# Per-head copies of the initial normalizer state and the convolution taps in spare PSUM columns, used by the vector engine's decode multiplies

A Trainium2 kernel in raw Bass, reviewed for correctness before it was run.

## The reference

~~~python
import math
import jax, jax.numpy as jnp
from jax import lax
import numpy as np
D_MODEL = 2048
BATCH = 1
SEQ = 256
DEPTH = 1
DEC_BATCH = 8
DEC_SEQ = 4
PAST_LEN = 2048
PAGE_SIZE = 128
D_MIX = D_MODEL
D_MLSTM = D_MIX // 2
N_HEADS = 4
HEAD_DIM = D_MLSTM // N_HEADS
D_CONV = D_MIX - D_MLSTM
CONV_WIDTH = 31
D_FF = 5632
CHUNK = 64
EPS = 1e-6
FFN_RES = 0.5
D_IN = 4 * D_MLSTM + 2 * D_CONV + 2 * N_HEADS
kernel_name = "hymba_mlstm_conformerconv_macaron_step"
def rmsnorm(x, g):
    xf = x.astype(jnp.float32)
    y = xf * lax.rsqrt(jnp.mean(xf * xf, axis=-1, keepdims=True) + EPS)
    return (y * g.astype(jnp.float32)).astype(x.dtype)
def layernorm(x, g, b):
    xf = x.astype(jnp.float32)
    mu = jnp.mean(xf, axis=-1, keepdims=True)
    var = jnp.mean(jnp.square(xf - mu), axis=-1, keepdims=True)
    y = (xf - mu) * lax.rsqrt(var + EPS)
    return (y * g.astype(jnp.float32) + b.astype(jnp.float32)).astype(x.dtype)
def swiglu(x, w_gate, w_up, w_down):
    return (jax.nn.silu(x @ w_gate) * (x @ w_up)) @ w_down
def mlstm_chunkwise(q, k, v, ig, lf, C0, n0, m0):
    B, T, H, Dh = q.shape
    L = math.gcd(T, CHUNK)
    nc = T // L
    def to_chunks(a):
        return jnp.moveaxis(a.reshape((B, nc, L) + a.shape[2:]), 1, 0)
    mask = jnp.tril(jnp.ones((L, L), dtype=bool))
    def step(carry, inp):
        C, n, m = carry
        qc, kc, vc, igc, lfc = inp
        bt = jnp.cumsum(lfc, axis=1).transpose(0, 2, 1)
        it = igc.transpose(0, 2, 1)
        D = bt[..., :, None] - bt[..., None, :] + it[..., None, :]
        D = jnp.where(mask, D, -jnp.inf)
        inter = bt + m[..., None]
        m_t = jnp.maximum(inter, jnp.max(D, axis=-1))
        w_intra = jnp.exp(D - m_t[..., None])
        w_inter = jnp.exp(inter - m_t)
        s = jnp.einsum('blhd,bshd->bhls', qc, kc) * w_intra
        num = (jnp.einsum('bhls,bshd->blhd', s, vc)
               + jnp.einsum('blhd,bhde->blhe', qc, C) * w_inter.transpose(0, 2, 1)[..., None])
        den = jnp.sum(s, axis=-1) + jnp.einsum('blhd,bhd->bhl', qc, n) * w_inter
        denom = jnp.maximum(jnp.abs(den), jnp.exp(-m_t))
        h = num / denom.transpose(0, 2, 1)[..., None]
        m_new = m_t[..., -1]
        g_state = jnp.exp(bt[..., -1] + m - m_new)
        g_keys = jnp.exp(bt[..., -1:] - bt + it - m_new[..., None])
        C_new = g_state[..., None, None] * C + jnp.einsum('bhs,bshd,bshe->bhde', g_keys, kc, vc)
        n_new = g_state[..., None] * n + jnp.einsum('bhs,bshd->bhd', g_keys, kc)
        return (C_new, n_new, m_new), h
    xs = (to_chunks(q), to_chunks(k), to_chunks(v), to_chunks(ig), to_chunks(lf))
    (C, n, m), hs = lax.scan(step, (C0, n0, m0), xs)
    h = jnp.moveaxis(hs, 0, 1).reshape(B, T, H, Dh)
    return h, C, n, m
def conformer_conv(a, b, conv_state, w_dw, b_dw, g_ln, b_ln):
    u = a * jax.nn.sigmoid(b)
    up = jnp.concatenate([conv_state.astype(u.dtype), u], axis=1)
    y = lax.conv_general_dilated(up, w_dw[:, None, :].astype(u.dtype), window_strides=(1,),
                                 padding='VALID', dimension_numbers=('NWC', 'WIO', 'NWC'),
                                 feature_group_count=D_CONV) + b_dw
    y = jax.nn.silu(layernorm(y, g_ln, b_ln))
    return y, up[:, -(CONV_WIDTH - 1):, :]
def layer(x, C0, n0, m0, conv0, p):
    B, T, _ = x.shape
    x = x + FFN_RES * rmsnorm(swiglu(rmsnorm(x, p['g_ffn1_pre']), p['w_ffn1_gate'], p['w_ffn1_up'],
                                     p['w_ffn1_down']), p['g_ffn1_post'])
    h = rmsnorm(x, p['g_mix_pre'])
    proj = h @ p['w_in']
    sizes = [D_MLSTM] * 4 + [D_CONV] * 2 + [N_HEADS] * 2
    cuts = np.cumsum(sizes)[:-1].tolist()
    q, k, v, o, ga, gb, ig, fg = jnp.split(proj, cuts, axis=-1)
    f32 = jnp.float32
    qh = q.astype(f32).reshape(B, T, N_HEADS, HEAD_DIM)
    kh = k.astype(f32).reshape(B, T, N_HEADS, HEAD_DIM) * (HEAD_DIM ** -0.5)
    vh = v.astype(f32).reshape(B, T, N_HEADS, HEAD_DIM)
    i_pre = ig.astype(f32) + p['b_igate'].astype(f32)
    log_f = jax.nn.log_sigmoid(fg.astype(f32) + p['b_fgate'].astype(f32))
    hm, C, n, m = mlstm_chunkwise(qh, kh, vh, i_pre, log_f, C0.astype(f32), n0.astype(f32), m0.astype(f32))
    hm = (jax.nn.sigmoid(o.astype(f32)) * hm.reshape(B, T, D_MLSTM)).astype(x.dtype)
    hc, conv_new = conformer_conv(ga, gb, conv0, p['w_dw'], p['b_dw'], p['g_conv_ln'], p['b_conv_ln'])
    mix = jnp.concatenate([hm, hc.astype(x.dtype)], axis=-1) @ p['w_out']
    x = x + rmsnorm(mix, p['g_mix_post'])
    x = x + FFN_RES * rmsnorm(swiglu(rmsnorm(x, p['g_ffn2_pre']), p['w_ffn2_gate'], p['w_ffn2_up'],
                                     p['w_ffn2_down']), p['g_ffn2_post'])
    return x, C, n, m, conv_new
def setup_inputs(seed: int = 0) -> dict:
    key = jax.random.key(seed)
    ks = iter(jax.random.split(key, 40))
    nrm = lambda shape, s: jax.random.normal(next(ks), shape, jnp.float32) * s
    gain = lambda shape: 1.0 + nrm(shape, 0.05)
    Lr = DEPTH
    b_f = jnp.broadcast_to(jnp.linspace(3.0, 6.0, N_HEADS, dtype=jnp.float32), (Lr, N_HEADS)) + nrm((Lr, N_HEADS), 0.01)
    return {
        "x_prompt": nrm((BATCH, SEQ, D_MODEL), 1.0),
        "x_sample": nrm((DEC_BATCH, DEC_SEQ, D_MODEL), 1.0),
        "state_mlstm_C": nrm((Lr, DEC_BATCH, N_HEADS, HEAD_DIM, HEAD_DIM), 0.1),
        "state_mlstm_n": nrm((Lr, DEC_BATCH, N_HEADS, HEAD_DIM), 0.1),
        "state_mlstm_m": nrm((Lr, DEC_BATCH, N_HEADS), 1.0),
        "state_conv": nrm((Lr, DEC_BATCH, CONV_WIDTH - 1, D_CONV), 0.5),
        "g_ffn1_pre": gain((Lr, D_MODEL)),
        "w_ffn1_gate": nrm((Lr, D_MODEL, D_FF), D_MODEL ** -0.5),
        "w_ffn1_up": nrm((Lr, D_MODEL, D_FF), D_MODEL ** -0.5),
        "w_ffn1_down": nrm((Lr, D_FF, D_MODEL), D_FF ** -0.5),
        "g_ffn1_post": gain((Lr, D_MODEL)),
        "g_mix_pre": gain((Lr, D_MODEL)),
        "w_in": nrm((Lr, D_MODEL, D_IN), D_MODEL ** -0.5),
        "b_igate": nrm((Lr, N_HEADS), 0.1),
        "b_fgate": b_f,
        "w_dw": nrm((Lr, CONV_WIDTH, D_CONV), CONV_WIDTH ** -0.5),
        "b_dw": nrm((Lr, D_CONV), 0.02),
        "g_conv_ln": gain((Lr, D_CONV)),
        "b_conv_ln": nrm((Lr, D_CONV), 0.02),
        "w_out": nrm((Lr, D_MIX, D_MODEL), D_MIX ** -0.5),
        "g_mix_post": gain((Lr, D_MODEL)),
        "g_ffn2_pre": gain((Lr, D_MODEL)),
        "w_ffn2_gate": nrm((Lr, D_MODEL, D_FF), D_MODEL ** -0.5),
        "w_ffn2_up": nrm((Lr, D_MODEL, D_FF), D_MODEL ** -0.5),
        "w_ffn2_down": nrm((Lr, D_FF, D_MODEL), D_FF ** -0.5),
        "g_ffn2_post": gain((Lr, D_MODEL)),
    }
def reference(x_prompt, x_sample, state_mlstm_C, state_mlstm_n, state_mlstm_m, state_conv,
              g_ffn1_pre, w_ffn1_gate, w_ffn1_up, w_ffn1_down, g_ffn1_post,
              g_mix_pre, w_in, b_igate, b_fgate, w_dw, b_dw, g_conv_ln, b_conv_ln, w_out, g_mix_post,
              g_ffn2_pre, w_ffn2_gate, w_ffn2_up, w_ffn2_down, g_ffn2_post):
    sdt = state_mlstm_C.dtype
    Bp = x_prompt.shape[0]
    xp, xs = x_prompt, x_sample
    Cp_l, np_l, mp_l, cp_l = [], [], [], []
    Cs_l, ns_l, ms_l, cs_l = [], [], [], []
    for l in range(DEPTH):
        p = {
            'g_ffn1_pre': g_ffn1_pre[l], 'w_ffn1_gate': w_ffn1_gate[l], 'w_ffn1_up': w_ffn1_up[l],
            'w_ffn1_down': w_ffn1_down[l], 'g_ffn1_post': g_ffn1_post[l],
            'g_mix_pre': g_mix_pre[l], 'w_in': w_in[l], 'b_igate': b_igate[l], 'b_fgate': b_fgate[l],
            'w_dw': w_dw[l], 'b_dw': b_dw[l], 'g_conv_ln': g_conv_ln[l], 'b_conv_ln': b_conv_ln[l],
            'w_out': w_out[l], 'g_mix_post': g_mix_post[l],
            'g_ffn2_pre': g_ffn2_pre[l], 'w_ffn2_gate': w_ffn2_gate[l], 'w_ffn2_up': w_ffn2_up[l],
            'w_ffn2_down': w_ffn2_down[l], 'g_ffn2_post': g_ffn2_post[l],
        }
        C0 = jnp.zeros((Bp, N_HEADS, HEAD_DIM, HEAD_DIM), jnp.float32)
        n0 = jnp.zeros((Bp, N_HEADS, HEAD_DIM), jnp.float32)
        m0 = jnp.zeros((Bp, N_HEADS), jnp.float32)
        conv0 = jnp.zeros((Bp, CONV_WIDTH - 1, D_CONV), xp.dtype)
        xp, Cp, npp, mp, cp = layer(xp, C0, n0, m0, conv0, p)
        xs, Cs, ns, ms, cs = layer(xs, state_mlstm_C[l], state_mlstm_n[l], state_mlstm_m[l], state_conv[l], p)
        Cp_l.append(Cp.astype(sdt)); np_l.append(npp.astype(sdt)); mp_l.append(mp.astype(sdt)); cp_l.append(cp.astype(sdt))
        Cs_l.append(Cs.astype(sdt)); ns_l.append(ns.astype(sdt)); ms_l.append(ms.astype(sdt)); cs_l.append(cs.astype(sdt))
    return (xp, xs,
            jnp.stack(Cp_l), jnp.stack(np_l), jnp.stack(mp_l), jnp.stack(cp_l),
            jnp.stack(Cs_l), jnp.stack(ns_l), jnp.stack(ms_l), jnp.stack(cs_l))
_drawn_inputs = setup_inputs
def setup_inputs(seed=0):
    import zlib
    import numpy as np
    out = dict(_drawn_inputs(seed))
    spreads = {}
    factors = {'b_dw': 3.473, 'b_conv_ln': 7.614, 'g_ffn2_post': 3.455}
    for name, (base, spread) in spreads.items():
        noise = np.random.default_rng([zlib.crc32(name.encode()), seed]).standard_normal(out[name].shape)
        drawn = base * np.exp(spread * noise) if base else spread * noise
        out[name] = __import__('jax').numpy.asarray(drawn.astype(out[name].dtype))
    for name, factor in factors.items():
        out[name] = (out[name] * factor).astype(out[name].dtype)
    return out
~~~

## The kernel before

This version passed the check below.

Parts that the change does not touch are left out, as marked.

~~~python
from contextlib import ExitStack
import concourse.bass as bass
import concourse.mybir as mybir
import numpy as np
F32 = mybir.dt.float32
F32R = mybir.dt.float32r
ALU = mybir.AluOpType
ACT = mybir.ActivationFunctionType
AX_X = mybir.AxisListType.X
P = 128
D_MODEL = 2048
D_FF = 5632
SEQ = 256
NB, NT = 8, 4
NS = NB * NT
TOK = SEQ + NS
H, DH = 4, 256
DC = DH // P
D_MLSTM = H * DH
D_CONV = D_MODEL - D_MLSTM
TAPS = 31
HIST = TAPS - 1
EPS = 1e-6
XC = D_MODEL // P
CC = D_CONV // P
CH = 8
SLOTS = 4
PIECE = CH * P
HALF = PIECE // 2
FF_HALVES = (24, 20)
HEAD_TILES = 12
LOOK = 3
SQ_BUFS = 2
START_SPLITS = {2: 3, 3: 5, 4: 7, 5: 8, 6: 10, 7: 11, 8: 13, 9: 14}
X_GROUPS = ((0, 1), (1, 2), (2, 3), (3, 4), (4, 5), (5, 7), (7, 9), (9, 12), (12, 16))
NEXT_SPLITS = {4: 5, 5: 8, 6: 10, 7: 12, 8: 14, 9: 15}
NEXT_LOW = {4: 7, 5: 9, 6: 11, 7: 13, 8: 15, 9: 16, 10: 16, 11: 16}
LAST_GROUPS = ((0, 2), (2, 4), (4, 6), (6, 8), (8, 10), (10, 11))
LAST_POOL = ((11, 12), (12, 14), (14, 16))
LAST_BANK = 5
LATE_BANK = (7, 6, 5, 7)
BLOCKS = (0, P, TOK - P)
FIRST = 5
UP_PIECES = [2 * n * XC // CH for n in FF_HALVES]
DOWN_PIECES = [XC * n // CH for n in FF_HALVES]
FFN_PIECES = sum(UP_PIECES) + sum(DOWN_PIECES)
FFN_TILES = sum(2 * n + XC for n in FF_HALVES)
EARLY_P, EARLY_T = FFN_PIECES, FFN_TILES
HEAD_P, HEAD_T = EARLY_P + XC // CH, EARLY_T + 1
OUT_P, OUT_T = EARLY_P + H * HEAD_TILES * XC // CH, EARLY_T + H * HEAD_TILES
FFN2_P, FFN2_T = OUT_P + XC * XC // CH, OUT_T + XC
PIECES = FFN2_P + FFN_PIECES
GAINS = ("g_ffn1_pre", "g_ffn1_post", "g_mix_pre", "g_mix_post", "g_ffn2_pre", "g_ffn2_post")
V_TAP = len(GAINS) * XC
V_BDW = V_TAP + CC * TAPS
V_GLN = V_BDW + CC
V_BLN = V_GLN + CC
VEC = V_BLN + CC
R_BM, R_EM, R_WI, R_GK, ROWS = 0, TOK, 2 * TOK, 2 * TOK + NS, 3 * TOK + NS
PADT = 1 + SEQ + NB * (1 + NT)
UP_W = HIST + SEQ + NB * (HIST + NT)
DEC_AT = HIST + SEQ
DEC_W = HIST + NT
NEW_C = UP_W - SEQ
MIX = OUT_P - HEAD_P
CONV_AT = (0, 18, 42, 66)
KEYS_AT = (8, 30, 54, 78)
GATE_O_AT = (26, 50, 74, 90)
EARLY = (1, "a0")
GATE_M = 32
TAP_PAIRS = (4, 3, 3, 4)
TAPS_FROM = (13, 10, 10, 10)
LATE = (2, 0, 0, 3)
QUERY_AT = ((16, 4), (14, 1), (14, 1), (16, 1))
ATTEND_AT = ((17, 5), (15, 5), (15, 5), (17, 5))
MIX_FROM = (FIRST - 1) * XC // CH
DVE_LO = {h + k for h in KEYS_AT[1:3] for k in (12, 13, 14, 20, 21)} | {h + k for h in KEYS_AT[:1] for k in (18, 20)} | {MIX + k for k in (-9, -6, -5, -4, -1, 0, 1, 2, 4)}
Q_GROUP = 4
# ... lines 79 to 89 left out
TILE_KINDS = tile_kinds()
def tile_of(h, kind):
    return EARLY_T if (h, kind) == EARLY else HEAD_T + TILE_KINDS.index((h, kind))
SPARE_BANK = {4: 5, 5: 6, 6: 7, 7: 4, EARLY_T: 5, tile_of(0, "k0"): 6, tile_of(0, "k1"): 7,
# ... lines 94 to 118 left out
def hybrid_layer_kernel(nc, stream, x_in, vecs, gate_w, gate_vec, c_in, n_in, conv_in,
                        y_out, cp_out, np_out, cs_out, ns_out, m_out, conv_out):
    with ExitStack() as ctx:
        def sb(name, shape, dt=F32):
            return ctx.enter_context(nc.sbuf_tensor(name, shape, dt))
        def sem(name):
            return ctx.enter_context(nc.semaphore(name))
# ... lines 126 to 152 left out
        row_copy = nc.dram_tensor("row_copy", [H, ROWS], F32, kind="Internal").ap()
        turned_v = nc.dram_tensor("turned_v", [SEQ // NS, NS, DC, H, P // NS, NS], F32, kind="Internal").ap()
        turned_k = nc.dram_tensor("turned_k", [SEQ // NS, NS, DC, H, P // NS, NS], F32, kind="Internal").ap()
# ... lines 156 to 168 left out
        C = place("C", [P, NB, DC, DH])
# ... lines 170 to 196 left out
        prod_at = arena[0]
        prod = place("prod", [P, NT, NB, TAPS])
        lnb = place("lnb", [P, 7, TOK], F32, upad_at)
        assert upad_at + 4 * 7 * TOK <= arena[0]
# ... lines 201 to 203 left out
        assert prod_at + 4 * (R_GK + SEQ + P) <= arena[0]
        n0 = place("n0", [P, H, DC, NB])
        nns = place("nns", [P, H, DC, NB])
        nnp = place("nnp", [P, H, DC])
        nred = place("nred", [P, DC, NB])
        ntmp = place("ntmp", [P, DC, NB])
        mask = place("mask", [P, NB])
        qwn = place("qwn", [P, DC, NS])
        cap = place("cap", [P, NS])
        turn = place("turn", [P, 2])
        sel = place("sel", [P, NS + H])
        gv = place("gv", [H, 2 + NB])
        mout = place("mout", [H, 1 + NB])
        assert arena[0] <= nc.sbuf_usable_end, (arena, nc.sbuf_usable_end)
        rowc, rowg = both[0:H, :], both[NS:NS + H, :]
        def squares(h):
            flat = prod[:, :, :, :].rearrange("p t b k -> p (t b k)") if h < H - 1 else bc[:, 0, :]
            return flat[:, 0:DC * SEQ].rearrange("p (c s) -> p c s", c=DC)
        key_squares = qkvo[:, 2, :, :].rearrange("p c t -> p (c t)")[:, 0:DC * SEQ].rearrange("p (c s) -> p c s", c=DC)
        ysum = rpost
        own = bass.AP(ident, 0, [[P, P], [Q_GROUP * NT, NB // Q_GROUP], [NS + NT, Q_GROUP], [1, NT]])
        qct = sq[:, :, :].rearrange("p a t -> p (a t)")[:, 0:DH]
        kv4 = cpr[:, :, :].rearrange("p c e -> p (c e)").rearrange("p (a c m) -> p a c m", a=2, c=DC)
        psum = ctx.enter_context(nc.psum_tensor("bank", [P, 8, 512], F32))
        bank = [psum[:, i, :] for i in range(8)]
        landed = [sem(f"piece_landed{s}") for s in range(SLOTS)]
        x_landed = [sem(f"x_landed{n}") for n in range(len(X_GROUPS))]
        half_landed, half_hi, half_lo = sem("half_landed"), sem("half_hi"), sem("half_lo")
        gain_landed, first_landed, first_hi, first_lo = (sem("gain_landed"), sem("first_landed"), sem("first_hi"),
                                                         sem("first_lo"))
        vec_landed, small_landed = sem("vec_landed"), sem("small_landed")
        gates_landed, gates_scaled = sem("gates_landed"), sem("gates_scaled")
        sel_zero, sel_ready = sem("sel_zero"), sem("sel_ready")
        gates_part, gates_kept, gates_done, gates_read = (sem("gates_part"), sem("gates_kept"), sem("gates_done"),
                                                          sem("gates_read"))
        hi_ready = sem("hi_ready")
        lo_ready = [sem(f"lo_ready{s}") for s in range(SLOTS)]
        piece_done = sem("piece_done")
        tile_evicted = sem("tile_evicted")
        consts_ready = sem("consts_ready")
        x_hi, x_ready, x_new = sem("x_hi"), sem("x_ready"), sem("x_new")
        sq_ready, ssq_added, ssq_clear, sq_rest = sem("sq_ready"), sem("ssq_added"), sem("ssq_clear"), sem("sq_rest")
        xsq_ready, xsq_sum, t_ready = sem("xsq_ready"), sem("xsq_sum"), sem("t_ready")
        norm_sum, norm_sd = sem("norm_sum"), sem("norm_sd")
        norm_fac, norm_row, rstd_ready, rpost_ready = (sem("norm_fac"), sem("norm_row"), sem("rstd_ready"),
                                                       sem("rpost_ready"))
        y_scaled, y_new, y_pool, pool_t = sem("y_scaled"), sem("y_new"), sem("y_pool"), sem("pool_t")
# ... lines 251 to 262 left out
        tr_done, dec_hi, dec_lo, vm_ready, tr_evicted = (sem("tr_done"), sem("dec_hi"), sem("dec_lo"),
                                                         sem("vm_ready"), sem("tr_evicted"))
        kv4_ready = sem("kv4_ready")
        qw_ready, den_ready = sem("qw_ready"), sem("den_ready")
        qc_done, qc_evicted, cu_done, cu_evicted = (sem("qc_done"), sem("qc_evicted"), sem("cu_done"),
                                                    sem("cu_evicted"))
        sc_done, st_ready, num_done, rden_ready, ro_ready = (sem("sc_done"), sem("st_ready"), sem("num_done"),
                                                             sem("rden_ready"), sem("ro_ready"))
        osig_ready, hm_ready, hm_hi, mix_ready, kg_ready = (
            sem("osig_ready"), sem("hm_ready"), sem("hm_hi"), sem("mix_ready"), sem("kg_ready"))
        c_landed, out_stored, small_stored = sem("c_landed"), sem("out_stored"), sem("small_stored")
        m_stored, conv_stored, cs_stored, cp_stored = (sem("m_stored"), sem("conv_stored"), sem("cs_stored"),
                                                       sem("cp_stored"))
        ln_sum, ln_cent, ln_sq, ln_pair, ln_sqsum = (sem("ln_sum"), sem("ln_cent"), sem("ln_sq"), sem("ln_pair"),
                                                     sem("ln_sqsum"))
        ln_var, ln_sd, ln_t, ln_sig, ln_silu, ln_hi, conv_ready = (
            sem("ln_var"), sem("ln_sd"), sem("ln_t"), sem("ln_sig"), sem("ln_silu"), sem("ln_hi"), sem("conv_ready"))
        out0_done = sem("out0_done")
        old_first, y_second, x_first, x_second = (sem("old_first"), sem("y_second"), sem("x_first"),
                                                  sem("x_second"))
        nn_ready = sem("nn_ready")
        cap_ready, cap_added = sem("cap_ready"), sem("cap_added")
        turn_ready, sums_ready = sem("turn_ready"), sem("sums_ready")
        v_turned, v_stored, v_landed = sem("v_turned"), sem("v_stored"), sem("v_landed")
        k_turned, k_stored, late_landed = sem("k_turned"), sem("k_stored"), sem("late_landed")
        late_done, late_copied = sem("late_done"), sem("late_copied")
        block = ctx.enter_context(nc.Block())
        def gain(name, c):
            k = GAINS.index(name) * XC + c
            return vec[:, k:k + 1]
        def padded(row, k):
            if k == 0:
                return row[:, 1:1 + SEQ]
            return row[:, 1 + SEQ:PADT].rearrange("h (b t) -> h b t", b=NB)[:, :, 1:1 + NT]
        def resets(row):
            return row[:, 1 + SEQ:PADT].rearrange("h (b t) -> h b t", b=NB)[:, :, 0:1]
        def compact(row, k):
            if k == 0:
                return row[:, 0:SEQ]
            return row[:, SEQ:TOK].rearrange("h (b t) -> h b t", b=NB)
        def four(ap):
            return ap.unsqueeze(2).broadcast_to([P, DC, P // NS, NS])
        g_f, g_az, g_e, g_arg, g_wi = (gt[:, k, :] for k in range(5))
        def conv_a(h, j):
# ... lines 307 to 316 left out
        def _(sp):
            def x_group(n):
                a, b = X_GROUPS[n]
                sp.dma_start(x[:, a:b, :], x_in[:, a:b, :]).then_inc(x_landed[n], 16)
            sp.dma_start(vec[:, 0:XC], vecs[:, 0:XC]).then_inc(gain_landed, 16)
            sp.dma_start(raw[:, 0, 0:FIRST * P], stream[0][:, 0:FIRST * P]).then_inc(first_landed, 16)
            x_group(1)
# ... lines 324 to 331 left out
            for s in range(SLOTS):
                x_group(5 + s)
                sp.wait_ge(lo_ready[s], 1)
                sp.dma_start(raw[:, s, :], stream[SLOTS + s]).then_inc(landed[s], 16)
            sp.dma_start(vec[:, XC:VEC], vecs[:, XC:VEC]).then_inc(vec_landed, 16)
            sp.dma_start(gwt[:, :, :], gate_w).then_inc(gates_landed, 16)
            with sp.Fori(2, PIECES // SLOTS) as m:
# ... lines 339 to 368 left out
        def _(pe):
# ... lines 370 to 558 left out
            def query_memory(h):
                pe.wait_ge(c_landed, 16 * (h + 1))
                pe.wait_ge(qw_ready, h + 1)
                pe.wait_ge(tap_chain, 2 * TAPS * (h + 1))
                if h == H - 1:
                    pe.wait_ge(ln_t, CC)
# ... lines 565 to 579 left out
            def attend(h):
# ... lines 581 to 583 left out
                if h:
                    pe.wait_ge(mix_ready, 2 * h)
                for e in range(DC):
                    out = bank[5 + e]
# ... lines 588 to 673 left out
            for n in range(4 * early):
# ... lines 675 to 678 left out
                if j == 0:
                    piece_start(OUT_P + p, 0, None)
                    pe.wait_ge(mix_ready, early)
                last = multiply(OUT_T + q, OUT_P + p, j, k, mh, ml, k == 0, False)
                if j == CH - 1:
# ... lines 684 to 696 left out
            piece_start(OUT_P + 7, 0, None)
            pe.wait_ge(mix_ready, 2 * H)
            for q in range(4):
                for n in range(DC):
# ... lines 701 to 725 left out
        def _(act):
            def split_hi(g, per=0, i=None):
# ... lines 728 to 730 left out
                if g >= SLOTS or i is not None:
                    act.wait_ge(piece_done, at(g - 3, per, i))
                act.activation(whi[:, g % SLOTS, :], raw[:, g % SLOTS, :], ACT.Copy).then_inc(hi_ready, 1)
            def load_table(k, func):
                act.activation(warm[:, k:k + 1], ones[:, 0:1], func)
# ... lines 736 to 743 left out
            def early_operands(pre, post):
                act.activation(scr[:, 0, :], x[:, 0, :], ACT.Copy, scale=gain(pre, 0)).then_inc(old_first, 1)
                act.activation(y[:, 1, :], y[:, 1, :], ACT.Copy, scale=gain(post, 1)).then_inc(y_second, 1)
            def x_operands(g, pre, stage, splits):
                n_new, n_x = (XC - 2) * stage, XC * (stage + 1)
                act.wait_ge(norm_row, 2 * stage + 2)
                act.activation(rpost[:, :], bank[5][:, 0:TOK], ACT.Copy).then_inc(rpost_ready, 1)
                for c in range(1, XC):
                    for p in splits:
                        if splits[p] == c:
                            split_hi(g + p)
                    if c == 1:
                        act.wait_ge(x_ready, n_x + 1)
                        act.activation(x[:, 0, :], bank[6][:, 0:TOK], ACT.Copy).then_inc(x_first, 1)
                        act.wait_ge(x_second, stage + 1)
                        act.wait_ge(x_hi, n_x + 1)
                    else:
                        act.wait_ge(x_new, n_new + c - 1)
                    act.activation(xh[:, c, :], x[:, c, :], ACT.Copy, scale=gain(pre, c)).then_inc(x_hi, 1)
                    act.activation(y[:, c, :], x[:, c, :], ACT.Square).then_inc(xsq_ready, 1)
                    if c == 1:
                        act.wait_ge(x_first, stage + 1)
                        act.activation(y[:, 0, :], x[:, 0, :], ACT.Square).then_inc(xsq_ready, 1)
            def first_operands():
# ... lines 768 to 770 left out
                def high(c):
                    group = [a <= c < b for a, b in X_GROUPS].index(True)
                    act.wait_ge(x_landed[group], 16)
                    act.activation(xh[:, c, :], x[:, c, :], ACT.Copy, scale=gain("g_ffn1_pre", c)).then_inc(x_hi, 1)
                def square(c):
                    act.activation(y[:, c, :], x[:, c, :], ACT.Square).then_inc(xsq_ready, 1)
                act.wait_ge(first_landed, 16)
                act.activation(whi[:, 0, 0:FIRST * P], raw[:, 0, 0:FIRST * P], ACT.Copy).then_inc(first_hi, 1)
                act.wait_ge(gain_landed, 16)
                act.wait_ge(x_hi, 1)
                high(1)
                act.wait_ge(landed[0], 16)
                act.activation(whi[:, 0, FIRST * P:PIECE], raw[:, 0, FIRST * P:PIECE], ACT.Copy).then_inc(hi_ready, 1)
                act.wait_ge(half_landed, 16)
                act.activation(whi[:, 1, 0:HALF], raw[:, 1, 0:HALF], ACT.Copy).then_inc(half_hi, 1)
                act.wait_ge(landed[1], 16)
                act.activation(whi[:, 1, HALF:PIECE], raw[:, 1, HALF:PIECE], ACT.Copy).then_inc(hi_ready, 1)
                for c in range(2, XC):
                    for p in START_SPLITS:
# ... lines 790 to 796 left out
            def ffn(g, T, f_from, sq_from, norm_at):
                for half, n in enumerate(FF_HALVES):
                    def gate_up(i, T, f, k, before, after):
# ... lines 800 to 807 left out
                        act.wait_ge(h_f32, at(f + 1, 2, i))
                        act.activation(hh[:, k, :], scr[:, 4, :], ACT.Copy).then_inc(h_hi, 1)
                    if half == 0:
                        load_table(norm_at, ACT.Sqrt)
# ... lines 812 to 843 left out
            def down_body(g, T, tiles, n, per, i, half, sq_from, d0, norm_at):
                t = 0
                for p in range(per):
                    split_hi(g + p + LOOK, per, i)
                    if (p + 1) * CH >= (t + 1) * n:
                        if half == 1:
# ... lines 850 to 868 left out
                            elif c == XC - 1:
                                act.activation(y[:, c, :], src, ACT.Copy).then_inc(tile_evicted, 1)
                        t += 1
            first_operands()
# ... lines 873 to 885 left out
            def gate_rows():
# ... lines 887 to 891 left out
                act.activation(rowg[:, SEQ:SEQ + P].rearrange("h (j i) -> h j i", i=NS),
                               g_arg[:, 0:NS].unsqueeze(1).broadcast_to([H, P // NS, NS]), ACT.Exp).then_inc(rows_ready, 1)
                act.activation(rows[:, R_WI:R_GK], g_wi[:, 0:NS], ACT.Exp).then_inc(rows_ready, 1)
                act.wait_ge(rows_ready, 5)
# ... lines 896 to 918 left out
            def spread_rows(h):
                act.dma_start(bc[:, h % 2, :], row_copy[h:h + 1, :].broadcast_to([P, ROWS])).then_inc(bc_landed[h % 2], 16)
            def head_part(h, k):
                if k == 6 and h:
# ... lines 923 to 944 left out
                if k == 8:
                    act.wait_ge(tile_evicted, tile_of(h, "v1") + 1)
                    for n in range(2):
                        last = act.activation(kv4[:, n, :, :].rearrange("p c (j t) -> p c j t", j=P // NS),
                                              four(qkvo[:, 1 + n, :, SEQ:TOK]), ACT.Copy)
                    last.then_inc(kv4_ready, 1)
                if k == 10:
# ... lines 952 to 955 left out
                    if h:
                        act.wait_ge(qc_evicted, h)
                    act.activation(vs[:, :], bank[7][:, 0:DH], ACT.Copy, scale=turn[:, 1:2])
                    act.activation(v4[:, :], bank[7][:, 0:DH], ACT.Copy, scale=col[:, 5, h:h + 1])
                    act.activation(k4[:, :], bank[7][:, DH:2 * DH], ACT.Copy).then_inc(dec_hi, 1)
                if k == 10:
                    act.wait_ge(v_turned, h + 1)
                    store_squares(turned_v, h, squares(h), v_stored)
                if k == 12:
                    act.wait_ge(v_stored, 64 * (h + 1))
                    if h:
                        act.wait_ge(num_done, 3 * h)
                    for t in range(2):
                        half = turned_v[4 * t:4 * t + 4, :, :, h, :, :].rearrange("j b c i a -> (j b) c (i a)")
                        act.dma_start(vtok[:, t, :].rearrange("p (c e) -> p c e", c=DC), half).then_inc(v_landed, 16)
                if k == 19:
                    act.wait_ge(k_turned, h + 1)
                    store_squares(turned_k, h, key_squares, k_stored)
                if k in (12, 13):
                    act.wait_ge(dec_lo, h + 1)
                    act.wait_ge(mask_ready, 1)
                    for b in range(4 * (k - 12), 4 * (k - 11)):
                        act.activation(vm[:, b, :], v4[:, :].bitcast(F32), ACT.Copy, scale=mask[:, b:b + 1])\
                           .then_inc(vm_ready, 1)
                if k == 20 + LATE[h]:
                    act.wait_ge(cu_evicted, NB * (h + 1))
                    act.dma_start(cs_out[h], C[:, :, :, :]).then_inc(cs_stored, 16)
            def gate_part(h, o):
                if o in (2, 4):
                    e = o // 2 - 1
                    act.wait_ge(tile_evicted, tile_of(h, f"o{e}") + 1)
                    if h:
                        act.wait_ge(hm_ready, 2 * h)
                    elif e == 0:
                        act.wait_ge(u_ready, 3)
                    act.activation(qkvo[:, 3, e, :], scr[:, 3, :], ACT.Sigmoid).then_inc(osig_ready, 1)
                if o in ((7, 7) if h == H - 1 else (5, 7)):
                    for e in (0, 1) if h == H - 1 else ((o - 5) // 2,):
                        act.wait_ge(hm_ready, 2 * h + e + 1)
                        act.activation(mh[:, h * DC + e, :], bank[5 + e][:, 0:TOK], ACT.Copy).then_inc(hm_hi, 1)
            def ln_part(p):
                if p == MIX - 6:
                    act.wait_ge(conv_stored, 16 * H)
                    act.wait_ge(u_ready, 2 * H)
                    act.wait_ge(ln_cent, 1)
                    act.activation(lnb[:, 0:4, :], yc[:, 0:4, :], ACT.Square).then_inc(ln_sq, 1)
# ... lines 1002 to 1007 left out
                if p in (MIX - 2, MIX - 1):
                    for c in range(4 * (p - MIX + 2), 4 * (p - MIX + 3)):
                        act.wait_ge(ln_t, c + 1)
                        out = lnb[:, c, :] if c < 7 else scr[:, 0, :]
                        act.activation(out, yc[:, c, :], ACT.Sigmoid, bias=vec[:, V_BLN + c:V_BLN + c + 1])\
                           .then_inc(ln_sig, 1)
                if p in (MIX + 1, MIX + 2):
                    n = p - MIX - 1
                    act.wait_ge(piece_done, OUT_P)
                    act.wait_ge(ln_silu, 4 * (n + 1))
                    act.activation(xh[:, 4 * n:4 * n + 4, :], yc[:, 4 * n:4 * n + 4, :], ACT.Copy).then_inc(ln_hi, 1)
            for p in range(MIX_FROM, MIX + 8):
                split_hi(HEAD_P + p + LOOK)
                if p == MIX_FROM:
                    load_table(2, ACT.Sqrt)
                    act.wait_ge(gates_part, 1)
                    act.activation(scr[:, 4, :], bank[7][:, 0:TOK], ACT.Copy).then_inc(gates_kept, 1)
                    pre_root(2)
                    load_table(7, ACT.Exp)
# ... lines 1027 to 1039 left out
            def out_squares(t, first, i):
                act.wait_ge(tile_evicted, at(OUT_T + t + 1, 4, i))
                act.wait_ge(ssq_added, at(SQ_BUFS + XC - 1 + t - 1, 4, i))
                if first:
                    act.wait_ge(mix_ready, 2 * H)
                act.activation(sq[:, t % 2, :], y[:, at(t, 4, i), :], ACT.Square).then_inc(sq_ready, 1)
            for t in range(4):
# ... lines 1047 to 1062 left out
            last_squares(last)
            act.activation(y[:, XC - 1, :], last, ACT.Copy).then_inc(tile_evicted, 1)
            post_root(3, 1.0)
            x_operands(FFN2_P, "g_ffn2_pre", 1, NEXT_SPLITS)
# ... lines 1067 to 1077 left out
            act.wait_ge(norm_row, 6)
            act.activation(rpost[:, :], bank[5][:, 0:TOK], ACT.Copy).then_inc(rpost_ready, 1)
            for h in range(H):
                store_memory(h)
        @block.vector
        def _(dve):
# ... lines 1084 to 1130 left out
            def residual(g, stage, T, post, pre):
# ... lines 1132 to 1134 left out
                dve.scalar_tensor_tensor(out=t, in0=y[:, 0, :], scalar=gain(post, 0), in1=bank[4][:, 0:TOK],
                                         op0=ALU.mult, op1=ALU.mult).then_inc(t_ready, 1)
                dve.wait_ge(t_ready, n_t + 1)
                dve.wait_ge(old_first, stage + 1)
                dve.scalar_tensor_tensor(out=xh[:, 0, :], in0=t, scalar=gain(pre, 0), in1=scr[:, 0, :],
                                         op0=ALU.mult, op1=ALU.add).then_inc(x_hi, 1)
                dve.wait_ge(x_hi, n_x + 1)
                dve.tensor_tensor(t, t, x[:, 0, :], ALU.add).then_inc(t_ready, 1)
                dve.wait_ge(t_ready, n_t + 2)
                dve.scalar_tensor_tensor(out=xl[:, 0, :], in0=t, scalar=gain(pre, 0), in1=xh[:, 0, :].bitcast(F32),
                                         op0=ALU.mult, op1=ALU.subtract).then_inc(x_ready, 1)
                for m, c in enumerate(range(2, XC)):
# ... lines 1147 to 1156 left out
                    dve.scalar_tensor_tensor(out=t, in0=y[:, c, :], scalar=gain(post, c), in1=bank[4][:, 0:TOK],
                                             op0=ALU.mult, op1=ALU.mult).then_inc(t_ready, 1)
                    dve.wait_ge(t_ready, n_t + m + 3)
                    dve.tensor_tensor(x[:, c, :], t, x[:, c, :], ALU.add).then_inc(x_new, 1)
                    x_lo(pre, c - 1, n_x)
# ... lines 1162 to 1249 left out
            def evict(p):
                h, kind = TILE_KINDS[p // 2 - 1]
                T = HEAD_T + p // 2 - 1
# ... lines 1253 to 1284 left out
            m0 = gv[:, 2:2 + NB].rearrange("h (b t) -> h b t", t=1)
            dve.wait_ge(small_landed, 32)
            dve.wait_ge(pads_ready, 2)
            dve.tensor_copy(resets(igp), m0)
# ... lines 1289 to 1331 left out
            dve.tensor_tensor(g_arg[:, 0:NS].rearrange("h (b t) -> h b t", b=NB), compact(rowc, 1),
                              bm_dec[:, :, NT - 1:NT].broadcast_to([H, NB, NT]), ALU.add)
            dve.tensor_tensor(g_wi[:, 0:NS].rearrange("h (b t) -> h b t", b=NB), bm_dec,
                              m0.broadcast_to([H, NB, NT]), ALU.add).then_inc(args_ready, 1)
            dve.tensor_copy(mout[:, 0:1], mrun[:, SEQ:SEQ + 1])
            dve.tensor_copy(mout[:, 1:1 + NB].rearrange("h (b t) -> h b t", t=1),
                            padded(mrun, 1)[:, :, NT - 1:NT]).then_inc(m_ready, 1)
            dve.wait_ge(cap_ready, 1)
            dve.tensor_reduce(ntmp[:, 0, :].rearrange("p (r j) -> p r j", j=Q_GROUP), own, AX_X, ALU.add)
            link(dve.tensor_reduce(turn[:, 1:2], cap[:, :], AX_X, ALU.max))
            dve.tensor_reduce(turn[:, 0:1], ntmp[:, 0, :], AX_X, ALU.add).then_inc(turn_ready, 1)
            dve.tensor_scalar(turn[:, 1:2], turn[:, 1:2], 0.0, None, ALU.is_ge).then_inc(turn_ready, 1)
            def tap(h, j, k):
                n = 2 * TAPS * h + 2 * k + j
                w = vec[:, V_TAP + (2 * h + j) * TAPS + k:V_TAP + (2 * h + j) * TAPS + k + 1]
                acc = bank[4][:, j * SEQ:(j + 1) * SEQ]
                out = acc if k < TAPS - 1 else yc[:, 2 * h + j, 0:SEQ]
                if k == 0:
                    b = vec[:, V_BDW + 2 * h + j:V_BDW + 2 * h + j + 1]
                    ins = dve.tensor_scalar(out, up_prompt(j, SEQ), w, b, ALU.mult, ALU.add)
                else:
                    dve.wait_ge(tap_chain, n - 1)
                    ins = dve.scalar_tensor_tensor(out=out, in0=up_prompt(j, SEQ, k), scalar=w, in1=acc,
                                                   op0=ALU.mult, op1=ALU.add)
                ins.then_inc(tap_chain, 1)
            def conv_decode(h):
                dve.wait_ge(v_stored, 64 * min(h + 1, H - 1))
                for j in range(2):
                    n = 2 * h + j
                    if n:
                        dve.wait_ge(red_ready, n)
                    windows = bass.AP(upad, j * UP_W + DEC_AT, [[2 * UP_W, P], [1, NT], [DEC_W, NB], [1, TAPS]])
                    taps = bass.AP(vec, V_TAP + n * TAPS, [[VEC, P], [0, NT], [0, NB], [1, TAPS]])
                    dve.tensor_tensor(prod[:, :, :, :], windows, taps, ALU.mult).then_inc(prod_ready, 1)
                    dve.wait_ge(prod_ready, n + 1)
                    y_dec = yc[:, n, SEQ:TOK].rearrange("p (b t) -> p t b", t=NT)
                    dve.tensor_reduce(y_dec, prod[:, :, :, :], AX_X, ALU.add).then_inc(red_ready, 1)
                for j in range(2):
                    n = 2 * h + j
                    dve.wait_ge(red_ready, n + 1)
                    dve.wait_ge(tap_chain, 2 * TAPS * (h + 1))
                    dve.tensor_scalar(yc[:, n, SEQ:TOK], yc[:, n, SEQ:TOK], vec[:, V_BDW + n:V_BDW + n + 1], None, ALU.add)\
                       .then_inc(conv_done, 1)
            def conv_part(h, c):
                if c == TAPS_FROM[h]:
                    dve.wait_ge(u_ready, 2 * h + 2)
                    dve.wait_ge(args_ready, 1)
                    if h:
                        dve.wait_ge(cu_evicted, NB * h)
                first = TAP_PAIRS[h] * (c - TAPS_FROM[h])
                if 0 <= first < TAPS:
                    for k in range(first, min(first + TAP_PAIRS[h], TAPS)):
                        for j in range(2):
                            tap(h, j, k)
                if h == H - 1 and c == TAPS_FROM[h] + -(-TAPS // TAP_PAIRS[h]):
                    conv_decode(h)
            def head_part(h, k):
# ... lines 1389 to 1407 left out
                        last = dve.transpose(out=key_squares[:, c, :], in_=scr[:, 5 + c, 0:SEQ])
                    last.then_inc(k_turned, 1)
                if k == 11:
                    dve.wait_ge(dec_hi, h + 1)
                    for r in (NS, 3 * NS):
                        dve.scalar_tensor_tensor(out=v4[r:r + NS, :], in0=bank[7][r:r + NS, 0:DH],
                                                 scalar=col[r:r + NS, 5, h:h + 1], in1=v4[r:r + NS, :].bitcast(F32),
                                                 op0=ALU.mult, op1=ALU.subtract)
                    half = slice(2 * NS, P)
                    dve.tensor_tensor(k4[half, :], bank[7][half, DH:2 * DH], k4[half, :].bitcast(F32), ALU.subtract)\
                       .then_inc(dec_lo, 1)
                if k == 12:
                    dve.wait_ge(tile_evicted, tile_of(h, "q1") + 1)
                    dve.wait_ge(bc_landed[h % 2], 16 * (h // 2 + 1))
                    if h:
                        dve.wait_ge(num_done, 3 * h)
                    n, groups = Q_GROUP * NT, NB // Q_GROUP
                    w = bc[:, h % 2, R_WI:R_GK].rearrange("p (r i) -> p r i", r=groups).unsqueeze(1)
                    link(dve.tensor_tensor(bass.AP(qw, 0, [[DC * groups * NS, P], [groups * NS, DC], [NS + n, groups], [1, n]]),
                                           qkvo[:, 0, :, SEQ:TOK].rearrange("p c (r i) -> p c r i", r=groups),
                                           w.broadcast_to([P, DC, groups, n]), ALU.mult))
                    for r in range(groups):
                        old = n0[:, h, :, Q_GROUP * r:Q_GROUP * (r + 1)].unsqueeze(3).broadcast_to([P, DC, Q_GROUP, NT])
                        last = dve.tensor_tensor(qwn[:, :, n * r:n * (r + 1)].rearrange("p c (b t) -> p c b t", t=NT),
                                                 qw[:, :, r, n * r:n * (r + 1)].rearrange("p c (b t) -> p c b t", t=NT),
                                                 old, ALU.mult)
                    link(last)
                    dve.tensor_tensor(qwn[:, 0, :], qwn[:, 0, :], qwn[:, 1, :], ALU.add).then_inc(qw_ready, 1)
                if k == 13:
                    dve.wait_ge(sc_done, h + 1)
                    dve.wait_ge(w_ready, h + 1)
                    if h:
                        dve.wait_ge(num_done, 3 * h)
                        dve.wait_ge(ro_ready, 2 * h)
                    n = SEQ + P
                    dve.tensor_tensor(st[:, 0:n], bank[7][:, 0:n], wt[:, 0:n], ALU.mult)
                    again = bank[5][:, 0:P + NS]
                    link(dve.tensor_tensor(again, bank[7][:, SEQ:n + NS], wt[:, SEQ:n + NS], ALU.mult))
                    dve.tensor_tensor(st[:, n:n + NS].rearrange("p (r j t) -> p r j t", j=Q_GROUP, t=NT),
                                      again[:, P:P + NS].rearrange("p (r j t) -> p r j t", j=Q_GROUP, t=NT),
                                      own, ALU.add).then_inc(st_ready, 1)
                    dve.tensor_tensor(scr[:, 4, P:SEQ], again[:, 0:P], st[:, P:SEQ], ALU.add)
                    dve.tensor_tensor(scr[:, 4, SEQ:TOK], again[:, P:P + NS], qwn[:, 0, :], ALU.add)\
                       .then_inc(sums_ready, 1)
# ... lines 1452 to 1485 left out
            def gate_part(h, o):
# ... lines 1487 to 1493 left out
                if o in ((7,) if late else (6, 8)):
                    for e in (0, 1) if late else (o // 2 - 3,):
                        dve.wait_ge(hm_hi, 2 * h + e + 1)
                        dve.tensor_tensor(ml[:, h * DC + e, :], bank[5 + e][:, 0:TOK],
                                          mh[:, h * DC + e, :].bitcast(F32), ALU.subtract).then_inc(mix_ready, 1)
            def ln_part(p):
                mean = bank[4][:, 0:TOK]
# ... lines 1501 to 1577 left out
        def _(pool):
# ... lines 1579 to 1593 left out
            def ffn(g, T, f_from, stage, k):
                for half, n in enumerate(FF_HALVES):
# ... lines 1596 to 1603 left out
                    if half == 0:
                        if stage == 0:
# ... lines 1606 to 1608 left out
                            pool.tensor_tensor(gwt[:, :, :], gwt[:, :, :], vec[:, mix_gain:mix_gain + XC].unsqueeze(2)
                                               .broadcast_to([P, XC, GATE_M]), ALU.mult).then_inc(gates_scaled, 1)
                        pool.wait_ge(xsq_sum, k + 1)
                        split_lo(g + 12)
# ... lines 1613 to 1655 left out
            second_chunk(0)
            pool.dma_start(gv[:, :], gate_vec).then_inc(small_landed, 16)
            pool.dma_start(n0[:, :, :, :], n_in).then_inc(small_landed, 16)
            pool.memset(lfb[:, :], 0.0)
            pool.memset(lfm[:, :], -3.0e38)
# ... lines 1661 to 1788 left out
def kernel(**inputs):
# ... lines 1790 to 1829 left out
    args = {k: nc.dram_tensor(k, v.shape, F32, kind="ExternalInput").ap() for k, v in arrays.items()}
    args |= {k: nc.dram_tensor(k, s, F32, kind="ExternalOutput").ap() for k, s in outs.items()}
# ... lines 1832 to 1846 left out
~~~

## The change

The decode multiplies for the query-normalizer product and the depthwise convolution read both tensor inputs from SBUF, so they compete with GpSimd for the shared read port. The change has the scalar engine copy each head's `n0` slice, and for all heads but the last its 62 tap weights, into unused columns of PSUM bank 6 at step 11 of the head. The vector engine then takes one input from PSUM. A new semaphore `spare_ready` hands the copies over, and waits on `t_ready` and `mix_ready` keep the scalar engine off bank 6 while earlier users hold it.

~~~diff
--- before.py
+++ after.py
@@ -225,8 +225,10 @@
         qct = sq[:, :, :].rearrange("p a t -> p (a t)")[:, 0:DH]
         kv4 = cpr[:, :, :].rearrange("p c e -> p (c e)").rearrange("p (a c m) -> p a c m", a=2, c=DC)
         psum = ctx.enter_context(nc.psum_tensor("bank", [P, 8, 512], F32))
         bank = [psum[:, i, :] for i in range(8)]
+        n0_bank = bank[6][:, TOK:TOK + DC * NB]
+        taps_bank = bank[6][:, TOK + DC * NB:TOK + DC * (NB + TAPS)]
         landed = [sem(f"piece_landed{s}") for s in range(SLOTS)]
         x_landed = [sem(f"x_landed{n}") for n in range(len(X_GROUPS))]
         half_landed, half_hi, half_lo = sem("half_landed"), sem("half_hi"), sem("half_lo")
         gain_landed, first_landed, first_hi, first_lo = (sem("gain_landed"), sem("first_landed"), sem("first_hi"),
@@ -280,8 +282,9 @@
         out0_done = sem("out0_done")
         old_first, y_second, x_first, x_second = (sem("old_first"), sem("y_second"), sem("x_first"),
                                                   sem("x_second"))
         nn_ready = sem("nn_ready")
+        spare_ready = sem("spare_ready")
         cap_ready, cap_added = sem("cap_ready"), sem("cap_added")
         turn_ready, sums_ready = sem("turn_ready"), sem("sums_ready")
         v_turned, v_stored, v_landed = sem("v_turned"), sem("v_stored"), sem("v_landed")
         k_turned, k_stored, late_landed = sem("k_turned"), sem("k_stored"), sem("late_landed")
@@ -976,8 +979,17 @@
                     act.wait_ge(mask_ready, 1)
                     for b in range(4 * (k - 12), 4 * (k - 11)):
                         act.activation(vm[:, b, :], v4[:, :].bitcast(F32), ACT.Copy, scale=mask[:, b:b + 1])\
                            .then_inc(vm_ready, 1)
+                if k == 11:
+                    act.wait_ge(t_ready, 2 * XC)
+                    act.wait_ge(small_landed, 32)
+                    if h:
+                        act.wait_ge(mix_ready, 2 * h)
+                    act.activation(n0_bank, n0[:, h, :, :].rearrange("p c b -> p (c b)"), ACT.Copy).then_inc(spare_ready, 1)
+                    if h < H - 1:
+                        of_head = V_TAP + DC * h * TAPS
+                        act.activation(taps_bank, vec[:, of_head:of_head + DC * TAPS], ACT.Copy).then_inc(spare_ready, 1)
                 if k == 20 + LATE[h]:
                     act.wait_ge(cu_evicted, NB * (h + 1))
                     act.dma_start(cs_out[h], C[:, :, :, :]).then_inc(cs_stored, 16)
             def gate_part(h, o):
@@ -1361,8 +1373,11 @@
                     if n:
                         dve.wait_ge(red_ready, n)
                     windows = bass.AP(upad, j * UP_W + DEC_AT, [[2 * UP_W, P], [1, NT], [DEC_W, NB], [1, TAPS]])
                     taps = bass.AP(vec, V_TAP + n * TAPS, [[VEC, P], [0, NT], [0, NB], [1, TAPS]])
+                    if h < H - 1:
+                        dve.wait_ge(spare_ready, 2 * (h + 1))
+                        taps = taps_bank[:, j * TAPS:(j + 1) * TAPS].unsqueeze(1).unsqueeze(1).broadcast_to([P, NT, NB, TAPS])
                     dve.tensor_tensor(prod[:, :, :, :], windows, taps, ALU.mult).then_inc(prod_ready, 1)
                     dve.wait_ge(prod_ready, n + 1)
                     y_dec = yc[:, n, SEQ:TOK].rearrange("p (b t) -> p t b", t=NT)
                     dve.tensor_reduce(y_dec, prod[:, :, :, :], AX_X, ALU.add).then_inc(red_ready, 1)
@@ -1425,10 +1440,12 @@
                     w = bc[:, h % 2, R_WI:R_GK].rearrange("p (r i) -> p r i", r=groups).unsqueeze(1)
                     link(dve.tensor_tensor(bass.AP(qw, 0, [[DC * groups * NS, P], [groups * NS, DC], [NS + n, groups], [1, n]]),
                                            qkvo[:, 0, :, SEQ:TOK].rearrange("p c (r i) -> p c r i", r=groups),
                                            w.broadcast_to([P, DC, groups, n]), ALU.mult))
+                    n0_of = n0_bank.rearrange("p (c b) -> p c b", c=DC)
+                    dve.wait_ge(spare_ready, 2 * h + 1)
                     for r in range(groups):
-                        old = n0[:, h, :, Q_GROUP * r:Q_GROUP * (r + 1)].unsqueeze(3).broadcast_to([P, DC, Q_GROUP, NT])
+                        old = n0_of[:, :, Q_GROUP * r:Q_GROUP * (r + 1)].unsqueeze(3).broadcast_to([P, DC, Q_GROUP, NT])
                         last = dve.tensor_tensor(qwn[:, :, n * r:n * (r + 1)].rearrange("p c (b t) -> p c b t", t=NT),
                                                  qw[:, :, r, n * r:n * (r + 1)].rearrange("p c (b t) -> p c b t", t=NT),
                                                  old, ALU.mult)
                     link(last)
~~~

## The check

The check is the build for the chip, then a run in the instruction-level simulator with its race detector on. The run must end, and the outputs must be finite and agree with the reference within bounds. The ways it can end:

A. it passes
B. a data race: two accesses to the same memory (SBUF, PSUM or DRAM) that nothing orders, a PSUM bank conflict among them
C. a semaphore race: a wait that different increments can meet, or an increment or clear that is not ordered with a wait and can change what the wait sees
D. deadlock or hang: instructions wait on each other for ever, whether the build finds the cycle, the simulator stops, or the run times out
E. NaN or inf turns up in an output or on the way
F. wrong values: finite, but they differ from the reference by more than the check allows
G. a read of memory that was never written or still holds another tile's data, or an access out of bounds
H. the build refuses the kernel: no space, an operand or instruction that the hardware rules do not allow, or a check of the builder such as low-precision accumulation
I. the chip stops the program with an error

## The review, before the run

**Layout.** `n0_bank` is columns 288 to 303 of bank 6 and `taps_bank` is columns 304 to 365, inside the 512 fp32 of a bank. The visible attend, mix and residual accesses use columns 0:TOK. The tap source `V_TAP + DC * h * TAPS` with a `j * TAPS` offset matches the old `V_TAP + n * TAPS` for n = 2h+j. The `(c b)` flattening of `n0` is undone by the same split. Everything is fp32, and each multiply has one PSUM input. Safe.

**`spare_ready`.** ACT alone increments it: 1, 2, 3, 4, 5, 6, then 7 for the last head. DVE waits for 2h+1 (1, 3, 5, 7) and for 2(h+1) (2, 4, 6). The counts agree. The last head's `conv_decode` runs from `conv_part`, around step 6 of that head, and keeps reading `vec`.

**Inputs.** `small_landed` receives 16 from `gv` and 16 from `n0`, so 32 is right. ACT already read later gains from `vec` in `x_operands`.

**Reuse between heads.** `mix_ready >= 2*h` follows the previous head's reads of bank 6. The mix of heads 0 to 2 falls at pieces 34, 58 and 82, before ACT's copies at 41, 65 and 89. No cycle there.

**Same bank, different columns.** The PSUM page of the Trainium skill says that two engines collide by bank and quadrant, not by address. The `n0` read is ordered before attend through `qw_ready` and `st_ready`. The tap read in `conv_decode` is less clear. For heads 0 to 2 its call is in omitted lines, and `attend(h)` writes bank 6 near steps 15 to 17. It is safe if `conv_decode` precedes a DVE signal that attend awaits, or follows a wait on attend's last matmul or on PE work issued after attend.

**`act.wait_ge(t_ready, 2 * XC)`: the place that deserves the least trust.** This asks for 32.
- In `residual`, chunk 0 increments `t_ready` twice, confirmed by the waits `n_t + 1` and `n_t + 2`.
- The loop `for m, c in enumerate(range(2, XC))` increments it once per trip, confirmed by `n_t + m + 3`. That is 14 trips.
- One call therefore gives 2 + 14 = 16 = XC. Chunk 1 goes through `x_second` instead.

Only the stage 0 residual precedes the heads. Reaching 32 there needs `n_t` = 16 at stage 0. The counters that do start at XC, `x_hi` and `x_ready`, use `n_x = XC * (stage + 1)`. `n_t` is a separate name in the same function, which points to `XC * stage`, so 0 at stage 0. No visible line raises `t_ready` in the opening phase: ACT's `first_operands` signals `x_hi` and `xsq_ready`, among others, but not `t_ready`. The value at head 0 is then 16, and 2 * XC is the total after stage 1.

Stage 1 cannot run first:
- ACT stops at head 0, step 11, before its first `spare_ready` increment.
- DVE stops at step 12 on `dve.wait_ge(spare_ready, 2 * h + 1)`, that is 1.
- PE runs out of `lo_ready`, because ACT makes the high halves only about three pieces ahead (`LOOK = 3`).
- The stage 1 residual comes after the output projection, which waits for `mix_ready` 8, and DVE never gets there.

ACT waits for `t_ready`, which waits for DVE, which waits for ACT. That is a closed cycle.

The wait is also unnecessary. In `x_operands` ACT already waited for `x_new` through its 14th increment, for `x_ready`, and made the `x_first` copy itself. At step 8 it waited for the head's `v1` eviction.

The remaining doubt is omitted code, lines 1084 to 1134, which could raise `t_ready` another 16 times earlier. If so, the wait is harmless and only the bank 6 question remains.

A 22%, B 14%, C 2%, D 57%, E 1%, F 1%, G 2%, H 1%, I 0%

Forecast: D.

## The result

The version deadlocked.

~~~text
DeadlockException: Deadlock detected!
simulate(): machine quiescent with 31 timeline(s) still parked — deadlock:
  core 0 I-11645: parked on SemWait { wait: SyncWait { sync_type: semaphore, id: 238, ant_name: Some("spare_ready"), wait_mode: sem_ge_imm, wait_value: Some(1), wait_reg: None }, receive_overhead_ns: 7 }
  core 0 I-11646: parked on DeviceAcquire { device: Engine { engine: DVE, component: WAIT_STAGE }, role: OTHER, parts: DeviceParts { mask: 65535, mode: 0 } }
  core 0 I-11648: parked on DeviceAcquire { device: Engine { engine: DVE, component: WAIT_STAGE }, role: OTHER, parts: DeviceParts { mask: 65535, mode: 0 } }
  core 0 I-11650: parked on DeviceAcquire { device: Engine { engine: DVE, component: WAIT_STAGE }, role: OTHER, parts: DeviceParts { mask: 65535, mode: 0 } }
  core 0 I-11652: parked on DeviceAcquire { device: Engine { engine: DVE, component: WAIT_STAGE }, role: OTHER, parts: DeviceParts { mask: 65535, mode: 0 } }
  core 0 I-11654: parked on DeviceAcquire { device: Engine { engine: DVE, component: WAIT_STAGE }, role: OTHER, parts: DeviceParts { mask: 65535, mode: 0 } }
  core 0 I-11656: parked on DeviceAcquire { device: Engine { engine: DVE, component: WAIT_STAGE }, role: OTHER, parts: DeviceParts { mask: 65535, mode: 0 } }
  core 0 I-11658: parked on DeviceAcquire { device: Engine { engine: DVE, component: WAIT_STAGE }, role: OTHER, parts: DeviceParts { mask: 65535, mode: 0 } }
  core 0 I-11660: parked on DeviceAcquire { device: Engine { engine: DVE, component: WAIT_STAGE }, role: OTHER, parts: DeviceParts { mask: 65535, mode: 0 } }
  core 0 I-13534: parked on SemWait { wait: SyncWait { sync_type: semaphore, id: 130, ant_name: Some("hi_ready"), wait_mode: sem_ge_imm, wait_value: Some(290), wait_reg: None }, receive_overhead_ns: 35 }
  core 0 I-13536: parked on DeviceAcquire { device: Engine { engine: Pool, component: WAIT_STAGE }, role: OTHER, parts: DeviceParts { mask: 65535, mode: 0 } }
  core 0 I-13538: parked on DeviceAcquire { device: Engine { engine: Pool, component: WAIT_STAGE }, role: OTHER, parts: DeviceParts { mask: 65535, mode: 0 } }
  core 0 I-13540: parked on DeviceAcquire { device: Engine { engine: Pool, component: WAIT_STAGE }, role: OTHER, parts: DeviceParts { mask: 65535, mode: 0 } }
  core 0 I-13542: parked on DeviceAcquire { device: Engine { engine: Pool, component: WAIT_STAGE }, role: OTHER, parts: DeviceParts { mask: 65535, mode: 0 } }
  core 0 I-13544: parked on DeviceAcquire { device: Engine { engine: Pool, component: WAIT_STAGE }, role: OTHER, parts: DeviceParts { mask: 65535, mode: 0 } }
[cut]
~~~

## The repair

A later version passed the same check. Against the failing version:

~~~diff
--- before.py
+++ after.py
@@ -975,26 +975,26 @@
                     act.wait_ge(k_turned, h + 1)
                     store_squares(turned_k, h, key_squares, k_stored)
                 if k in (12, 13):
                     act.wait_ge(dec_lo, h + 1)
                     act.wait_ge(mask_ready, 1)
                     for b in range(4 * (k - 12), 4 * (k - 11)):
                         act.activation(vm[:, b, :], v4[:, :].bitcast(F32), ACT.Copy, scale=mask[:, b:b + 1])\
                            .then_inc(vm_ready, 1)
                 if k == 11:
-                    act.wait_ge(t_ready, 2 * XC)
+                    act.wait_ge(t_ready, XC)
                     act.wait_ge(small_landed, 32)
                     if h:
                         act.wait_ge(mix_ready, 2 * h)
-                    act.activation(n0_bank, n0[:, h, :, :].rearrange("p c b -> p (c b)"), ACT.Copy).then_inc(spare_ready, 1)
                     if h < H - 1:
                         of_head = V_TAP + DC * h * TAPS
-                        act.activation(taps_bank, vec[:, of_head:of_head + DC * TAPS], ACT.Copy).then_inc(spare_ready, 1)
+                        act.activation(taps_bank, vec[:, of_head:of_head + DC * TAPS], ACT.Copy)
+                    act.activation(n0_bank, n0[:, h, :, :].rearrange("p c b -> p (c b)"), ACT.Copy).then_inc(spare_ready, 1)
                 if k == 20 + LATE[h]:
                     act.wait_ge(cu_evicted, NB * (h + 1))
                     act.dma_start(cs_out[h], C[:, :, :, :]).then_inc(cs_stored, 16)
             def gate_part(h, o):
                 if o in (2, 4):
                     e = o // 2 - 1
                     act.wait_ge(tile_evicted, tile_of(h, f"o{e}") + 1)
                     if h:
                         act.wait_ge(hm_ready, 2 * h)
@@ -1369,19 +1369,19 @@
             def conv_decode(h):
                 dve.wait_ge(v_stored, 64 * min(h + 1, H - 1))
                 for j in range(2):
                     n = 2 * h + j
                     if n:
                         dve.wait_ge(red_ready, n)
                     windows = bass.AP(upad, j * UP_W + DEC_AT, [[2 * UP_W, P], [1, NT], [DEC_W, NB], [1, TAPS]])
                     taps = bass.AP(vec, V_TAP + n * TAPS, [[VEC, P], [0, NT], [0, NB], [1, TAPS]])
                     if h < H - 1:
-                        dve.wait_ge(spare_ready, 2 * (h + 1))
+                        dve.wait_ge(spare_ready, h + 1)
                         taps = taps_bank[:, j * TAPS:(j + 1) * TAPS].unsqueeze(1).unsqueeze(1).broadcast_to([P, NT, NB, TAPS])
                     dve.tensor_tensor(prod[:, :, :, :], windows, taps, ALU.mult).then_inc(prod_ready, 1)
                     dve.wait_ge(prod_ready, n + 1)
                     y_dec = yc[:, n, SEQ:TOK].rearrange("p (b t) -> p t b", t=NT)
                     dve.tensor_reduce(y_dec, prod[:, :, :, :], AX_X, ALU.add).then_inc(red_ready, 1)
                 for j in range(2):
                     n = 2 * h + j
                     dve.wait_ge(red_ready, n + 1)
                     dve.wait_ge(tap_chain, 2 * TAPS * (h + 1))
@@ -1436,19 +1436,19 @@
                     dve.wait_ge(bc_landed[h % 2], 16 * (h // 2 + 1))
                     if h:
                         dve.wait_ge(num_done, 3 * h)
                     n, groups = Q_GROUP * NT, NB // Q_GROUP
                     w = bc[:, h % 2, R_WI:R_GK].rearrange("p (r i) -> p r i", r=groups).unsqueeze(1)
                     link(dve.tensor_tensor(bass.AP(qw, 0, [[DC * groups * NS, P], [groups * NS, DC], [NS + n, groups], [1, n]]),
                                            qkvo[:, 0, :, SEQ:TOK].rearrange("p c (r i) -> p c r i", r=groups),
                                            w.broadcast_to([P, DC, groups, n]), ALU.mult))
                     n0_of = n0_bank.rearrange("p (c b) -> p c b", c=DC)
-                    dve.wait_ge(spare_ready, 2 * h + 1)
+                    dve.wait_ge(spare_ready, h + 1)
                     for r in range(groups):
                         old = n0_of[:, :, Q_GROUP * r:Q_GROUP * (r + 1)].unsqueeze(3).broadcast_to([P, DC, Q_GROUP, NT])
                         last = dve.tensor_tensor(qwn[:, :, n * r:n * (r + 1)].rearrange("p c (b t) -> p c b t", t=NT),
                                                  qw[:, :, r, n * r:n * (r + 1)].rearrange("p c (b t) -> p c b t", t=NT),
                                                  old, ALU.mult)
                     link(last)
                     dve.tensor_tensor(qwn[:, 0, :], qwn[:, 0, :], qwn[:, 1, :], ALU.add).then_inc(qw_ready, 1)
                 if k == 13:
                     dve.wait_ge(sc_done, h + 1)
~~~

## Which parts matter

Each of these was run through the same check:

- only the part of the repair at lines 984 to 984 (from `act.wait_ge(t_ready, 2 * XC)`) of the failing version: failed with a data race ("PsumBankConflict: PSUM bank conflict (core 0): DVE READ(bank) and the earlier Activation WRITE(bank) both use PSUM bank 6, partitions 0-31, and nothing orders them: the earlier instruction is Activation instruction #505 and engine DVE is only synchronized with Activation instructions through #504. Two engines may not access one 2048-byte PSUM bank within the same 32-partition quadrant at the same time, reads included and whether or not their bytes overlap (here partitions 0-127 on Activation and 0-127 on DVE): the bank is one single-ported RAM per partit")
- the repair without its part at lines 988 to 991 (from `act.activation(n0_bank, n0[:, h, :, :].rearrange("p c b -> p (c b)"), `) of the failing version: failed with a data race ("PsumBankConflict: PSUM bank conflict (core 0): DVE READ(bank) and the earlier Activation WRITE(bank) both use PSUM bank 6, partitions 0-31, and nothing orders them: the earlier instruction is Activation instruction #505 and engine DVE is only synchronized with Activation instructions through #504. Two engines may not access one 2048-byte PSUM bank within the same 32-partition quadrant at the same time, reads included and whether or not their bytes overlap (here partitions 0-127 on Activation and 0-127 on DVE): the bank is one single-ported RAM per partit")
- only the part of the repair at lines 988 to 991 (from `act.activation(n0_bank, n0[:, h, :, :].rearrange("p c b -> p (c b)"), `) of the failing version: deadlocked, as before
- only the part of the repair at lines 1378 to 1378 (from `dve.wait_ge(spare_ready, 2 * (h + 1))`) of the failing version: deadlocked, as before
- only the part of the repair at lines 1445 to 1445 (from `dve.wait_ge(spare_ready, 2 * h + 1)`) of the failing version: deadlocked, as before
- the repair without its part at lines 984 to 984 (from `act.wait_ge(t_ready, 2 * XC)`) of the failing version: deadlocked, as before

## Why

**The fault.** The new ACT block at step 11 of each head opens with `act.wait_ge(t_ready, 2 * XC)`, which asks for 32. Each call of `residual` on DVE raises `t_ready` by 16. Chunk 0 gives two increments, confirmed by the waits `n_t + 1` and `n_t + 2`. The loop over `range(2, XC)` gives one per trip, which is 14. Only the stage 0 residual comes before the heads, so `t_ready` stands at 16 at head 0, and 32 is the total after stage 1.

**The cycle, in code order.**
- ACT at head 0, step 11 waits for `t_ready` 32. Its first `spare_ready` increment stands below that wait.
- DVE at head 0, step 12 waits on `dve.wait_ge(spare_ready, 2 * h + 1)`, which is 1. Its `mix_ready` increments and the stage 1 residual come later in its stream.
- PE's output projection, which feeds that residual, waits for `mix_ready` of `2 * H`, that is 8.

So ACT waits for a DVE residual that lies behind a DVE wait on ACT.

**The message.** DVE is parked on `spare_ready` with `wait_value: Some(1)`. Only the step 12 wait with h = 0 has that value, since `conv_decode` asks for 2, 4 or 6.

Pool is parked on `hi_ready` 290, which fits ACT's stopping place. `FFN_PIECES` is 176 + 88 = 264, so `HEAD_P` is 266. The 290th piece is number 289 = 266 + 20 + 3, so ACT would split it at p = 20 with `LOOK = 3`. `KEYS_AT[0]` is 8, so step 11 is p = 19, one earlier. This takes steps as counted from `KEYS_AT` and one `hi_ready` increment per piece, since the driving loop is left out. The printed text is cut before any line for ACT.

**What the runs decide.** The repair without its part at line 984 still deadlocks, so the wait for `2 * XC` cannot stay. Changing that line alone ends this deadlock and exposes a second fault: a bank 6 conflict between a DVE read and Activation instruction #505, with DVE synchronized only through #504.

The arithmetic fits. In the failing order the `n0` copy gives the first increment of each head and, in heads 0 to 2, the tap copy follows it. The wait for 2h + 1 passes after the `n0` copy, so DVE reads `n0_bank` while ACT may still be writing `taps_bank` in the same bank.

**The other parts.** Lines 988 to 991 put the tap copy first and leave one increment, on the last copy. The repair without this part gives the same conflict: its wait for h + 1 is 1 at head 0 and is met by the `n0` copy alone.

Lines 1378 and 1445 restate the waits for one increment per head. The old 2h + 1 would ask for 3 at head 1, when only 2 increments have been made. Neither line alone touches the deadlock, as the runs show. The repair without either one was not run.

Both cures are real. The first wait becomes one that earlier work meets. The second change makes DVE wait for both ACT writes.

**Not settled.** Whether the `t_ready` wait is needed at all is not shown. ACT already waited in `x_operands` for `x_new` through the 14th increment and for `x_ready`. A version without the wait was not run.

## On a chip

The deadlock would hang a chip as well: the Trainium skill's "Debugging Trainium Hangs" page lists unsatisfiable semaphore waits among the causes of kernel hangs. The bank conflict behind it could also do harm if the two accesses overlap in time, since the skill's "PSUM — Partial Sum Buffer" page reports an error status and wrong data when two engines use one bank and quadrant at once.

## The review in hindsight

The forecast was right, and so was the cause. The deciding step was the count in `residual`: 2 + 14 = 16 per call, so 32 is the total after stage 1. The trace of ACT, DVE and PE then closed the cycle. The runs also remove the review's remaining doubt: the wait is met at `XC` and not at `2 * XC`, so no omitted line supplies another 16 before head 0.

There is one flaw that the runs show. Under `spare_ready` the review concludes "The counts agree", and it then applies the bank and quadrant rule only to `attend(h)`. It did not ask what ACT does just after the increment that lets DVE through. The printed lines show it: the first increment sits on the `n0` copy, and the next instruction writes `taps_bank` in the same bank while DVE may be reading `n0_bank`. Counts that agree do not show that the writer has finished with the bank. The run with only line 984 changed failed on that conflict. The hazard the review left open, the tap read against `attend`, was not the one reported. This did not affect the letter, because the deadlock comes first.

## What to carry to other kernels

When a wait is added on a cumulative semaphore, count how many increments can have been made by that point in the program, not how many the whole kernel makes. If the missing ones lie behind a wait for something that the waiting engine does only after this wait, the kernel deadlocks.

When one engine makes several copies into a PSUM bank for another engine, put the signal on the last copy: a signal on an earlier one can let the reader into a bank that is still being written, even in other columns. After a deadlock is repaired, check the same lines again, since it can hide a race.
